# Two-layer model with GQA, MLA, differential attention and an RWKV scan

A Trainium2 kernel in Tile, and a series of changes to it. Each change is traced through the code, then its result is given.

`_run_layers` handles two layers, each with three attention branches and an RWKV branch, whose gated outputs are merged and projected. Python generators interleave the work: `beside` steps a leading generator and advances a filler at a given rate. During the scan, `rwkv_prepare` of the next group runs between steps of `rwkv_chunks`, using three `"B"` banks and a pool `cp2` in which most tags have one slot. Tile orders data and slot reuse by semaphores, and `tc.manual_schedule` keeps TensorE in written order around the scan. The `ada` vectors, 24 columns per layer, supply the shifts and scales for `make_xhat` and the gates for `gate_rows`.

## The inputs

The reference program's inputs, by name, type and shape:

~~~text
x: float32 [1, 512, 1024]
c: float32 [1, 1024]
ctx: float32 [1, 256, 1024]
c_ctx: float32 [1024]
ada_w: float32 [2, 1024, 3072]
ada_b: float32 [2, 3072]
in_w: float32 [2, 1024, 7840]
mla_q_norm: float32 [2, 256]
mla_w_uq: float32 [2, 256, 384]
mla_kv_norm: float32 [2, 128]
mla_w_ukv: float32 [2, 128, 512]
rwkv_mu: float32 [2, 2, 1024]
rwkv_w0: float32 [2, 2, 256]
rwkv_w_up: float32 [2, 2, 64, 256]
rwkv_a0: float32 [2, 2, 256]
rwkv_a_up: float32 [2, 2, 64, 256]
rwkv_k_k: float32 [2, 256]
rwkv_k_a: float32 [2, 256]
rwkv_r_k: float32 [2, 256]
rwkv_gn_w: float32 [2, 256]
rwkv_gn_b: float32 [2, 256]
gqa_q_norm: float32 [2, 64]
gqa_k_norm: float32 [2, 64]
diff_lambda: float32 [2, 4, 32]
diff_subln: float32 [2, 64]
merge_b: float32 [2, 4096]
branch_w: float32 [2, 4, 256, 1024]
out_w: float32 [2, 1024, 1024]
ln_g: float32 [2, 1024]
ln_b: float32 [2, 1024]
~~~

## The kernel

This version passes the check below. Parts that the changes do not touch are left out, as marked.

~~~python
import math
from contextlib import ExitStack
import numpy as np
import concourse.bass as bass
import concourse.tile as tile
from concourse import mybir
from concourse._compat import with_exitstack
F32 = mybir.dt.float32
F32R = mybir.dt.float32r
I32 = mybir.dt.int32
BF16 = mybir.dt.bfloat16
AF = mybir.ActivationFunctionType
ALU = mybir.AluOpType
AX = mybir.AxisListType
DEPTH = 2
D = 1024
CTX = 256
LAT = 512
T = CTX + LAT
NT = T // 128
NCT = CTX // 128
GRID_W = 64
MLA_SCALE = 96 ** -0.5
GQA_SCALE = 64 ** -0.5
DIFF_SCALE = 32 ** -0.5
HALF_DECAY = 0.5 * math.exp(-0.5)
ALPHA = (2 * DEPTH) ** 0.25
GN_EPS = 64e-5
WCOLS = 1152
WBUFS = 5
LEAD = (6, 1, 6)
RATE = (2.9, 1.8)
FILL = ((0.7, 0.65, 0.9), (0.5, 0.4, 0.5))
QN = 256
EB = 6
QB = 8
GC = 2
# ... lines 38 to 54 left out
def _offsets():
    off, o = {}, 0
    for n, c in _cols().items():
        off[n] = (o, len(c))
        o += 8 * len(c)
    return off, o
_PP = {}
# ... lines 62 to 66 left out
NPP = _o
_BC = {}
# ... lines 69 to 72 left out
NBC = _o
_BC_ATTN, _BC_RWKV = ("gqn", "gkn", "sub"), ("gnw", "gnb")
def _consts():
    c = {}
    row = np.repeat(np.arange(LAT // GRID_W), GRID_W).astype(np.float32)
    col = np.tile(np.arange(GRID_W), LAT // GRID_W).astype(np.float32)
# ... lines 79 to 88 left out
    for d in range(2):
# ... lines 90 to 93 left out
        for l in range(5):
# ... lines 95 to 101 left out
            side(f"lm{l}", np.tile(mm, (4, 1)))
    c["eye4"] = np.tile(np.eye(32), (4, 1))
    c["diag"] = np.kron(np.tile(np.eye(2), (2, 1)), np.ones((32, 32)))
    sm = np.ones((2 * GC, 65)); sm[:, 0] = 0
    c["sm0"] = np.tile(sm.reshape(1, 65 * 2 * GC), (128, 1))
# ... lines 107 to 113 left out
_ROPE = ("C64", "S64", "C32", "S32")
_ALWAYS = ("ident", "ones")
_MASKS = ("sm0", "sm1", "eye4", "diag", "gm") + tuple(f"lm{l}" for l in range(5))
# ... lines 117 to 128 left out
def _prep(inp):
# ... lines 130 to 164 left out
    return {k: np.ascontiguousarray(v) for k, v in f.items()}
def run(gen):
    while True:
        try:
            next(gen)
        except StopIteration as e:
            return e.value
def beside(first, second, rate):
    due = 0.0
    for w in first:
        due += rate * (1.0 if w is None else w)
        while due >= 1:
            due -= 1
            next(second, None)
class _Kernel:
    def __init__(self, ctx, tc, a, out, tap):
# ... lines 181 to 183 left out
        pool = lambda name, bufs=1, **k: ctx.enter_context(tc.tile_pool(name=name, bufs=bufs, **k))
# ... lines 185 to 195 left out
    def t(self, pool, shape, tag, dt=F32, bufs=None):
        self.n += 1
        k = {} if bufs is None else {"bufs": bufs}
        return pool.tile(shape, dt, tag=tag, name=f"{tag}_{self.n}", **k)
    def tap(self, name, ap):
        if self.tap_fn is not None:
            self.tap_fn(self, name, ap)
    def psum(self, **tags):
        st = ExitStack()
        self.ps = {}
        for k, (banks, bufs) in tags.items():
            self.ps[k] = (banks, st.enter_context(
                self.tc.tile_pool(name=f"ps{k}{self.n}", bufs=bufs, space=bass.MemoryType.PSUM)))
        return st
    def with_bank(self, gen, tag):
        while True:
            keep, self.ps["A"] = self.ps["A"], self.ps[tag]
# ... lines 213 to 219 left out
    def P(self, tag):
        banks, pool = self.ps[tag]
        return self.t(pool, [128, banks, 512] if banks > 1 else [128, 512], "ps")
# ... lines 223 to 232 left out
    def w_split(self, src, n, where=None, eng=None):
# ... lines 234 to 248 left out
        return hi, lo
    def mm3(self, outs, lh, ll, rh, rl, first, last):
        for p, (w, x) in enumerate(((lh, rh), (lh, rl), (ll, rh))):
            for o, s in outs:
                self.nc.tensor.matmul(o, lhsT=w, rhs=x[:, s] if s is not None else x,
                                      start=first and p == 0, stop=last and p == 2)
# ... lines 255 to 263 left out
    def load_consts(self):
# ... lines 265 to 275 left out
        nc.gpsimd.memset(self.cc, 0.0)
        nc.vector.tensor_tensor(out=self.cc[:, :16].rearrange("p (k c) -> p k c", c=2), in0=cc, in1=th, op=ALU.mult)
        self.sum4 = self.t(self.cp, [128, 2], "sum4")
        nc.vector.tensor_reduce(out=self.sum4, in_=self.ident.rearrange("p (g j) -> p j g", g=4)[:, :2], axis=AX.X, op=ALU.add)
        return vec
    def load_group(self, group, pool):
        lay, groups = _const_layout()
        o, n, names = groups[group]
        ct = self.t(pool, [128, n], "cst" + group, bufs=1)
        (self.nc.sync if group == "always" else self.nc.scalar).dma_start(out=ct, in_=self.a["cst"][:, o:o + n])
        for k in names:
            self.c[k] = ct[:, lay[k][1]:lay[k][1] + lay[k][2]]
    def load_masks(self, pool):
# ... lines 289 to 291 left out
        for i in range(0, n, 1024):
            raw = self.t(self.wp, [128, WCOLS], "wx", bufs=WBUFS)
            m = min(1024, n - i)
            self.nc.scalar.dma_start(out=raw[:, :m], in_=self.a["cst"][:, o + i:o + i + m])
# ... lines 296 to 298 left out
    def layer_vectors(self, l):
        nc = self.nc
        pp = self.t(self.cp, [128, NPP], "pp", bufs=2)
        nc.sync.dma_start(out=pp, in_=self.a["pp"][l])
        return {k: pp[:, o:o + w] for k, (o, w) in _PP.items()}
    def load_rows(self, l, names, pool):
        a, b = _BC[names[0]][0], sum(_BC[names[-1]])
        bc = self.t(pool, [128, b - a], "bc", bufs=1)
        self.nc.scalar.dma_start(out=bc, in_=self.a["bc"][l][a:b].partition_broadcast(128))
        self.bc = {k: bc[:, _BC[k][0] - a:sum(_BC[k]) - a] for k in names}
    def new_ada(self):
        return self.t(self.cp, [128, 24, 2], "ada", bufs=2)
    def ada(self, l, ad, pp, pool, blocks, ahead=None):
        nc = self.nc
        for b in blocks:
            ps = self.P("A")
            for q in range(4):
                c = (b * 4 + q) * 1024
                if ahead is None:
                    yield from self.take_w()
                    w = self.t(self.fp, [128, WCOLS], "wf", bufs=2) if self.fp is not None else self.t(self.wp, [128, WCOLS], "wx", bufs=WBUFS)
                else:
                    w = self.t(ahead[0], [128, 1024], "adaw", bufs=ahead[1])
                nc.sync.dma_start(out=w[:, :1024], in_=self.a["adaw"][l][:, c:c + 1024])
                for k in range(2):
                    i = 2 * q + k
                    nc.tensor.matmul(ps[32 * (i % 4):32 * (i % 4) + 32], lhsT=self.cc[:, 2 * i:2 * i + 32], rhs=w[:, k * 512:k * 512 + 512],
                                     start=i < 4, stop=i >= 4)
                self.wbusy = False
                yield
            row = self.t(pool, [128, 772], "E")
            nc.scalar.activation(out=row[:, :512], in_=ps, func=AF.Copy)
            ps = self.P("A")
            for j in range(4):
                nc.tensor.matmul(ps[:, 2 * j:2 * j + 2], lhsT=row[:, j * 128:(j + 1) * 128], rhs=self.sum4, start=True, stop=True)
            yield
            for j in range(4):
                jj = 4 * b + j
                nc.vector.tensor_scalar(out=ad[:, jj], in0=ps[:, 2 * j:2 * j + 2], scalar1=pp["ada_b"][:, jj:jj + 1],
                                        scalar2=1.0 if jj < 16 and jj % 2 == 0 else 0.0, op0=ALU.add, op1=ALU.add)
    def gate_rows(self, ad, seg):
        nc = self.nc
        g = self.t(self.hp, [128, 1024], f"gate{seg}", bufs=1)
        for h in range(2):
            ps = self.P("A")
            for k in range(4):
                nc.tensor.matmul(ps[:, k * 128:k * 128 + 128], lhsT=ad[:, 16 + 4 * h + k, seg:seg + 1].to_broadcast([128, 128]),
                                 rhs=self.ident, start=True, stop=True)
            nc.scalar.activation(out=g[:, 512 * h:512 * h + 512], in_=ps, func=AF.Copy)
        return g
    def normalise(self, x, eps, st=None, gain=None, shift=None):
        nc, v = self.nc, self.nc.vector
        if st is None:
            st = self.t(self.sp, [128, 2, 6], "lnst")
            for i in range(2):
                v.bn_stats(out=st[:, i], in_=x[:, 512 * i:512 * i + 512])
        m, r = self.layer_norm_stats(st, eps)
        if gain is None:
            nb = self.t(self.sp, [128, 1], "lnnb", bufs=4)
            v.scalar_tensor_tensor(out=nb, in0=m, scalar=-1.0, in1=r, op0=ALU.mult, op1=ALU.mult)
# ... lines 359 to 362 left out
    def normalise_all(self, xs, pool):
        nc, v = self.nc, self.nc.vector
        mv = self.t(pool, [128, NT, 2], "mv", bufs=1)
        for t, x in enumerate(xs):
            st = self.t(self.sp, [128, 2, 6], "lnst")
            for i in range(2):
# ... lines 369 to 373 left out
        v.scalar_tensor_tensor(out=nb, in0=mv[:, :, 0], scalar=-1.0, in1=r, op0=ALU.mult, op1=ALU.mult)
        for t, x in enumerate(xs):
            if t % 2:
                v.tensor_scalar(out=x, in0=x, scalar1=r[:, t:t + 1], scalar2=nb[:, t:t + 1], op0=ALU.mult, op1=ALU.add)
            else:
                nc.scalar.activation(out=x, in_=x, func=AF.Identity, scale=r[:, t:t + 1], bias=nb[:, t:t + 1])
    def make_xhat(self, d, xn, ad, mp):
        nc = self.nc
        m = self.t(mp, [128, T], "mt", bufs=3)
        for tt in self.parts(range(NT)):
            ps, w = self.tok_T(lambda t: xn[t][:, d * 128:(d + 1) * 128], 128, tt, "A")
            if tt[0] < NCT:
                nc.vector.tensor_scalar(out=m[:, w], in0=ps, scalar1=ad[:, 2 * d, 0:1],
                                        scalar2=ad[:, 2 * d + 1, 0:1], op0=ALU.mult, op1=ALU.add)
            else:
                nc.scalar.activation(out=m[:, w], in_=ps, func=AF.Identity, scale=ad[:, 2 * d, 1:2],
                                     bias=ad[:, 2 * d + 1, 1:2])
        out = []
        for _ in range(2):
            if self.xc is None:
                out.append(self.t(self.xp, [128, T], "xh", F32R))
            else:
                out.append((self.t(self.xc, [128, CTX], "xc", F32R), self.t(self.xp, [128, LAT], "xh", F32R)))
        for s in [slice(0, T)] if self.xc is None else [slice(0, CTX), slice(CTX, T)]:
            h, lo = (self.xtok(x, s) for x in out)
            if d % 2:
                nc.scalar.activation(out=h, in_=m[:, s], func=AF.Copy)
                nc.gpsimd.tensor_tensor(out=lo, in0=m[:, s], in1=h.bitcast(F32), op=ALU.subtract)
            else:
                nc.vector.tensor_copy(h, m[:, s])
                nc.vector.tensor_tensor(out=lo, in0=m[:, s], in1=h.bitcast(F32), op=ALU.subtract)
        self.xh.append(out[0])
        self.xl.append(out[1])
    @staticmethod
    def xtok(x, s):
        if not isinstance(x, tuple):
            return x[:, s]
        return x[0][:, s] if s.start < CTX else x[1][:, s.start - CTX:s.stop - CTX]
    def take_w(self):
        yield
        while self.wbusy:
            yield
        self.wbusy = True
    @staticmethod
    def cuts(mode):
        return {"even": [slice(0, 384), slice(384, T)], "seg": [slice(0, CTX), slice(CTX, T)], "lat": [slice(CTX, T)]}[mode]
# ... lines 420 to 483 left out
    def scr(self, n):
        return self.t(self.ep, [128, 772], "E")[:, :n]
    def rope(self, x, nh, n):
        v = self.nc.vector
        h = n // 2
        C = self.c[f"C{n}"].rearrange("p (t d) -> p t d", t=4)
        S = self.c[f"S{n}"].rearrange("p (t d) -> p t d", t=4)
# ... lines 491 to 498 left out
    def tok_T(self, src, n, toks, tag):
        ps = self.P(tag)
        for i, t in enumerate(toks):
            self.nc.tensor.transpose(ps[:n, i * 128:i * 128 + 128], src(t), self.ident)
        return ps[:n, :len(toks) * 128], slice(toks[0] * 128, (toks[-1] + 1) * 128)
    @staticmethod
    def parts(toks):
        return [p for p in ([t for t in toks if t < NCT], [t for t in toks if t >= NCT]) if p]
# ... lines 507 to 526 left out
    @staticmethod
    def halves(ap, like):
        return ap.rearrange("p (h c) -> p h c", h=2) if len(like.shape) == 3 else ap
    def scores(self, passes, t, den):
# ... lines 531 to 546 left out
    def values(self, es, den, tt, v2, O, col, split):
# ... lines 548 to 594 left out
        yield
    def attention(self, qt, O, operands, score, v2, split=True):
        units = [range(t, t + QN // 128) for t in range(qt[0], NT, QN // 128)]
        ops, es, at = [], [], dict(scored=0, units=0, valued=0)
        def first():
            for h in range(4):
                while h > at["scored"] + 1:
                    yield
                ops.append((yield from operands(h)))
# ... lines 604 to 661 left out
        def use(ps, s):
            nc.scalar.activation(out=sq[:, s], in_=ps, func=AF.Square)
            nc.scalar.activation(out=hi[:, s], in_=ps, func=AF.Copy, scale=gain)
            nc.vector.scalar_tensor_tensor(out=lo[:, s], in0=ps, scalar=gain, in1=hi[:, s].bitcast(F32),
                                           op0=ALU.mult, op1=ALU.subtract)
# ... lines 667 to 695 left out
        def use(t, o):
            o = o.rearrange("p (h c) -> p h c", h=4)
            nc.scalar.activation(out=Ks[:, t, :, :64], in_=o[..., :64], func=AF.Copy, scale=rk[:, t:t + 1])
            nc.scalar.activation(out=V2[:, t], in_=o[..., 64:], func=AF.Copy, scale=rk[:, t:t + 1])
# ... lines 700 to 704 left out
    def mla_attn(self, qt, O, Qs, Ks, V2):
        def operands(h):
            q, ql = yield from self.operand(lambda t: Qs[:, t, h * 96:(h + 1) * 96], 96, qt, "mla")
            k, kl = yield from self.operand(lambda t: Ks[:, t, h], 96, range(NT), "mla")
            return [(q, k, 96), (q, kl, 96), (ql, k, 96)]
        return self.attention(qt, O, operands, self.score, lambda k, h: V2[:, k, h], False)
    def score(self, op, t, den):
        return self.scores(op, t, den)
        yield
# ... lines 714 to 742 left out
        def use(t, o):
            nc.vector.tensor_copy(kr[:, t], o[:, 256:])
            nc.scalar.activation(out=Ks[:, t], in_=o[:, :128], func=AF.Copy)
            nc.scalar.activation(out=V2[:, t], in_=o[:, 128:256].rearrange("p (h d) -> p h d", h=2), func=AF.Copy)
# ... lines 747 to 818 left out
    def po(t):
        return 1 + 128 * t if t < NCT else 3 + 128 * t
    def shifted(self, l, name, idx, o, ctx=True):
        nc = self.nc
        raw = self.t(self.ep, [128, 772], "E")
        for a, b in ((0, 1), (257, 259), (771, 772)) if ctx else ((258, 259), (771, 772)):
            nc.gpsimd.memset(raw[:, a:b], 0.0)
        def use(ps, s):
            a = 1 if s.start == 0 else 259
            nc.scalar.activation(out=raw[:, a:a + s.stop - s.start], in_=ps, func=AF.Copy)
# ... lines 829 to 836 left out
    def rwkv_inputs(self, l):
        v, pp = self.nc.vector, self.pp
        small = lambda n, w: self.t(self.ip, [128, w], n)
        self.mu0 = small("mu0", 8)
        v.tensor_tensor(out=self.mu0, in0=pp["mup"], in1=pp["mun"], op=ALU.add)
        v.tensor_scalar(out=self.mu0, in0=self.mu0, scalar1=-1.0, scalar2=1.0, op0=ALU.mult, op1=ALU.add)
        self.hw0, self.ha0, self.c1, self.c2 = small("hw0", 4), small("ha0", 4), small("c1", 2), small("c2", 2)
        v.tensor_scalar(out=self.hw0, in0=pp["w0"], scalar1=0.5, scalar2=None, op0=ALU.mult)
        v.tensor_scalar(out=self.ha0, in0=pp["a0"], scalar1=0.5, scalar2=None, op0=ALU.mult)
        v.tensor_scalar(out=self.c2, in0=pp["ka"], scalar1=0.5, scalar2=None, op0=ALU.mult)
        v.tensor_scalar(out=self.c1, in0=self.c2, scalar1=-1.0, scalar2=1.0, op0=ALU.mult, op1=ALU.add)
        x = self.rin = {}
        self.hmb = self.t(self.cp, [128, 32], "hmb", bufs=1)
        v.tensor_scalar(out=self.hmb, in0=pp["mb"], scalar1=0.5, scalar2=None, op0=ALU.mult)
        self.nkk = small("nkk", 2)
        v.tensor_scalar(out=self.nkk, in0=pp["kk"], scalar1=-1.0, scalar2=None, op0=ALU.mult)
        self.bones = small("bones", 2)
        self.nc.gpsimd.memset(self.bones, 0.0)
        for h in range(2):
            self.nc.gpsimd.memset(self.bones[64 * h:64 * h + 64, h:h + 1], 1.0)
        self.krs = small("krs", 4 * NT)
        for n in "krv":
            x[n] = self.t(self.ip, [128, 2, 772], n)
        for n in ("wd", "ad"):
            x[n] = self.t(self.ip, [128, 772], n)
        for hp in range(2):
            for i, n in ((1, "k"), (0, "r"), (2, "v")):
                yield from self.shifted(l, f"{n}{hp}", 3 * hp + i, x[n][:, hp], n != "r" or l < DEPTH - 1)
                if n == "k":
                    self.key_norm(x["k"][:, hp], hp)
            if hp == 0:
                yield from self.shifted(l, "wd", 6, x["wd"])
                self.nc.scalar.activation(out=x["wd"], in_=x["wd"], func=AF.Tanh)
                yield from self.shifted(l, "ad", 7, x["ad"])
# ... lines 871 to 881 left out
    def rwkv_setup(self, l):
# ... lines 883 to 887 left out
        for n in ("wup", "aup"):
            self.lora[n] = self.t(self.rp, [128, 256], n, bufs=1)
            sc.dma_start(out=self.lora[n], in_=self.a[n][l])
        self.kkn = self.t(self.rp, [128, 2, 772], "kkn", bufs=1)
        for hp in range(2):
            for t in range(0, NT, 2):
                ps = self.P("B")
                for i in range(2):
                    nc.tensor.transpose(ps[:2, i * 128:i * 128 + 128], self.krs[:, 2 * (NT * hp + t + i):][:, :2], self.ident)
                rr = self.t(self.rp, [128, 256], "rr", bufs=1)[:2]
                sc.activation(out=rr, in_=ps[:2, :256], func=AF.Copy)
                ps = self.P("B")
                nc.tensor.matmul(ps[:, :256], lhsT=self.c["sel"][:2], rhs=rr, start=True, stop=True)
                s = slice(self.po(t), self.po(t) + 256)
                v.scalar_tensor_tensor(out=self.kkn[:, hp, s], in0=self.rin["k"][:, hp, s], scalar=self.nkk[:, hp:hp + 1],
                                       in1=ps[:, :256], op0=ALU.mult, op1=ALU.mult)
            yield
        self.YT = self.t(self.rp, [128, 2, T], "YT", bufs=1)
        self.ks = self.t(self.rp, [128, 2, 772], "ks", bufs=1)
    def rwkv_scan(self, l, need_ctx):
        yield from self.rwkv_setup(l)
        env = dict(need_ctx=need_ctx, ysum=set(), bsum=set())
        ng = T // (64 * GC)
        nc0 = CTX // (64 * GC)
        todo = list(zip(range(ng), list(range(nc0 - 1, -1, -1)) + list(range(ng - 1, nc0 - 1, -1))))
        S = self.t(self.cp2, [128, 4, 64], "S", bufs=2)
        self.nc.gpsimd.memset(S, 0.0)
        env["S"] = S
        st = {}
        yield from self.rwkv_prepare(env, todo[0], st)
        for n, gs in enumerate(todo):
            scan = self.rwkv_chunks(env, gs, st)
            st = {}
            prep = self.rwkv_prepare(env, todo[n + 1], st) if n + 1 < ng else iter(())
            for i, _ in enumerate(scan):
                if i % 2:
                    next(prep, None)
                yield
            yield from prep
    def rwkv_finish(self, l, Y, need_ctx):
        nc, v, sc, gp = self.nc, self.nc.vector, self.nc.scalar, self.nc.gpsimd
        toks = range(NT) if need_ctx else range(NCT, NT)
        pp, c = self.pp, self.c
        seg = ((1, 257, 0), (259, 771, 1))
        for hp in range(2):
            ks, r, vv, YT = self.ks[:, hp], self.rin["r"][:, hp], self.rin["v"][:, hp], self.YT[:, hp]
            for a, b, i in (seg if need_ctx else seg[1:]):
                psb = self.P("B")
                v.scalar_tensor_tensor(out=ks[:, a:b], in0=ks[:, a:b], scalar=pp["rk"][:, hp:hp + 1], in1=r[:, a:b],
                                       op0=ALU.mult, op1=ALU.mult)
                nc.tensor.matmul(psb[:, :b - a], lhsT=c["bones3"], rhs=ks[:, a:b], start=True, stop=True)
                v.tensor_tensor(out=ks[:, a:b], in0=vv[:, a:b], in1=psb[:, :b - a], op=ALU.mult)
            cs = slice(hp * 128, hp * 128 + 128)
            for tt in self.parts(toks):
                a, b, n, w = tt[0], tt[-1] + 1, 2 * len(tt), 128 * len(tt)
                psy, psk = self.P("B"), self.P("B")
                for i, t in enumerate(tt):
                    nc.tensor.transpose(psy[:, i * 128:i * 128 + 128], YT[:, t * 128:t * 128 + 128], self.ident)
                for i, t in enumerate(tt):
                    nc.tensor.transpose(psk[:, i * 128:i * 128 + 128], ks[:, self.po(t):self.po(t) + 128], self.ident)
                g3 = lambda ap: ap.rearrange("p (h d) -> p h d", d=64)
                bro = lambda ap: ap.unsqueeze(2).to_broadcast([128, n, 64])
                mean = self.t(self.sp, [128, n], "gmean")
                v.tensor_reduce(out=mean, in_=g3(psy[:, :w]), axis=AX.X, op=ALU.add)
                v.tensor_scalar(out=mean, in0=mean, scalar1=-1.0 / 64, scalar2=None, op0=ALU.mult)
                yc = YT[:, a * 128:b * 128]
                v.tensor_tensor(out=g3(yc), in0=g3(psy[:, :w]), in1=bro(mean), op=ALU.add)
                sq = self.kkn[:, hp, :w]
                sc.activation(out=sq, in_=yc, func=AF.Square)
                var = self.t(self.sp, [128, n], "gvar")
                v.tensor_reduce(out=var, in_=g3(sq), axis=AX.X, op=ALU.add)
                v.tensor_scalar(out=var, in0=var, scalar1=1.0 / 64, scalar2=GN_EPS, op0=ALU.mult, op1=ALU.add)
                rs = self.t(self.sp, [128, n], "grs")
                self.rsqrt(rs, var, [128, n])
                v.tensor_tensor(out=g3(yc), in0=g3(yc), in1=bro(rs), op=ALU.mult)
                row = lambda x: self.bc[x][:, cs].unsqueeze(1).to_broadcast([128, len(tt), 128])
                t3 = lambda ap: ap.rearrange("p (t c) -> p t c", t=len(tt))
                eng = v if hp == 1 else gp
                eng.tensor_tensor(out=t3(yc), in0=t3(yc), in1=row("gnw"), op=ALU.mult)
                eng.tensor_tensor(out=t3(yc), in0=t3(yc), in1=row("gnb"), op=ALU.add)
                v.tensor_tensor(out=Y[:, a:b, cs], in0=t3(yc), in1=t3(psk[:, :w]), op=ALU.add)
                yield
    def rwkv_prepare(self, env, gs, st):
        nc, v, sc, gp = self.nc, self.nc.vector, self.nc.scalar, self.nc.gpsimd
        c, rin = self.c, self.rin
        W = 64 * GC
        U = 2 * GC
        need_y = env["need_ctx"] or gs[0] * W >= CTX
        H = [slice(0, 64), slice(64, 128)]
        one = lambda shape, tag: self.t(self.cp2, [128, *shape], tag, bufs=1)
        tmp = lambda n: self.t(self.cp2, [128, 2 * GC * 65], "tmp", bufs=8)[:, :2 * GC * n].rearrange(
            "p (h c t) -> p h c t", h=2, c=GC)
        off = [self.po(g * W // 128) + (g * W) % 128 for g in gs]
        ch = lambda ap, d: ap[:, :, off[d]:off[d] + W].rearrange("p h (c t) -> p h c t", c=GC)
        spots = [(d, hp, i, (d * 2 + hp) * GC + i) for d in range(2) for hp in range(2) for i in range(GC)]
        place = lambda d, i: i if d == 0 else GC - 1 - i
        pss = [self.P("B") for _ in range(2)]
        for j, (n, x) in enumerate((("wup", "wd"), ("aup", "ad"))):
            for hp in range(2):
                for d in range(2):
                    o = (2 * j + hp) * W
                    nc.tensor.matmul(pss[d][:, o:o + W], lhsT=self.lora[n][H[d], hp * 128:hp * 128 + 128],
                                     rhs=rin[x][H[d], off[d]:off[d] + W], start=True, stop=True)
        lws, thas = [], []
        for d in range(2):
            pad, inc = 64 * d, slice(1 - d, 65 - d)
            pz = pss[d].rearrange("p (j h c t) -> p j h c t", j=2, h=2, c=GC)
            lw, tha = tmp(65), tmp(64)
            gp.memset(lw[:, :, :, pad:pad + 1], 0.0)
            for hp in range(2):
                col = 2 * d + hp
                sc.activation(out=lw[:, hp, :, inc], in_=pz[:, 0, hp], func=AF.Tanh, scale=0.5, bias=self.hw0[:, col:col + 1])
                sc.activation(out=tha[:, hp], in_=pz[:, 1, hp], func=AF.Tanh, scale=0.5, bias=self.ha0[:, col:col + 1])
            lws.append(lw)
            thas.append(tha)
        yield
        P = one([2, 2, GC, 65], "P")
        iPs = []
        for d in range(2):
            lw, inc = lws[d], slice(1 - d, 65 - d)
            sc.activation(out=lw[:, :, :, inc], in_=lw[:, :, :, inc], func=AF.Copy, bias=1.0)
            cum = tmp(65)
            f4 = lambda ap: ap.rearrange("p h c t -> p (h c t)")
            fl = lambda ap: f4(ap) if d == 0 else f4(ap)[:, ::-1]
            sm = c["sm0"] if d == 0 else c["sm1"][:, ::-1]
            v.tensor_tensor_scan(out=fl(cum), data0=sm, data1=fl(lw), initial=0.0, op0=ALU.mult, op1=ALU.add)
            sc.activation(out=P[:, d], in_=cum, func=AF.Exp, scale=-HALF_DECAY)
            iP = tmp(64)
            sc.activation(out=iP, in_=cum[:, :, :, inc], func=AF.Exp, scale=HALF_DECAY)
            iPs.append(iP)
        yield
        BKs = []
        for d, g in enumerate(gs):
            iP, tha, kkn = iPs[d], thas[d], ch(self.kkn, d)
            BK = self.t(self.cp2, [128, 2, GC, 3, 64], "BK", bufs=2)
            u = tmp(64)
            v.scalar_tensor_tensor(out=u, in0=tha, scalar=1.0, in1=kkn, op0=ALU.add, op1=ALU.mult)
            v.scalar_tensor_tensor(out=BK[:, :, :, 0], in0=u, scalar=-0.5, in1=iP, op0=ALU.mult, op1=ALU.mult)
            sc.activation(out=BK[:, :, :, 2], in_=BK[:, :, :, 0], func=AF.Copy)
            kd = tmp(64)
            for hp in range(2):
                sc.activation(out=kd[:, hp], in_=tha[:, hp], func=AF.Identity, scale=self.c2[:, hp:hp + 1], bias=self.c1[:, hp:hp + 1])
            v.tensor_tensor(out=kd, in0=kd, in1=ch(rin["k"], d), op=ALU.mult)
            v.tensor_tensor(out=BK[:, :, :, 1], in0=kd, in1=iP, op=ALU.mult)
            if need_y:
                if g in env["bsum"]:
                    gp.tensor_tensor(out=ch(self.ks, d), in0=ch(self.ks, d), in1=kd, op=ALU.add)
                else:
                    gp.tensor_copy(ch(self.ks, d), kd)
                    env["bsum"].add(g)
            BKs.append(BK)
        yield
        KR = one([2, 2, GC, 2, 64], "KR")
        for d in range(2):
            inc, exc = slice(1 - d, 65 - d), slice(d, 64 + d)
            v.tensor_tensor(out=KR[:, d, :, :, 0], in0=ch(self.kkn, d), in1=P[:, d, :, :, exc], op=ALU.mult)
            if need_y:
                v.tensor_tensor(out=KR[:, d, :, :, 1], in0=ch(rin["r"], d), in1=P[:, d, :, :, inc], op=ALU.mult)
        pe = one([GC, 2, 2], "pe")
        for d in range(2):
            for i in range(GC):
                gp.tensor_copy(pe[:, place(d, i), d], P[:, d, :, i, 64 * (1 - d)])
        yield
        G = [one([2, 2, GC, 128], f"G{h}") for h in range(2)]
        n = 128 if need_y else 64
        flat = lambda ap: ap.rearrange("p a b -> p (a b)")
        for d in range(2):
            ps = [self.P("B") for _ in range(2)]
            for hp in range(2):
                for i in range(GC):
                    o = (hp * GC + i) * 128
                    for h in range(2):
                        nc.tensor.matmul(ps[h][:, o:o + n], lhsT=flat(BKs[d][H[h], hp, i, h:h + 2]),
                                         rhs=flat(KR[H[h], d, hp, i])[:, :n], start=True, stop=True)
            gm = c["gm"][:, d * 128:d * 128 + n].unsqueeze(1).to_broadcast([128, U, n])
            for h in range(2):
                v.tensor_tensor(out=G[h][:, d].rearrange("p h c t -> p (h c) t")[:, :, :n],
                                in0=ps[h].rearrange("p (u t) -> p u t", u=U)[:, :, :n], in1=gm, op=ALU.mult)
            yield
        BT = [one([2, 2, GC, 64], f"BT{h}") for h in range(2)]
        ps = [self.P("B") for _ in range(2)]
        for d, hp, i, u in spots:
            for h in range(2):
                nc.tensor.transpose(ps[h][:, u * 64:u * 64 + 64], flat(BKs[d][H[h], hp, i, h:h + 2]), self.ident[H[h], H[h]])
        for h in range(2):
            sc.activation(out=BT[h].rearrange("p d h c t -> p (d h c t)"), in_=ps[h][:, :8 * 64], func=AF.Copy)
        yield
        SV = one([GC, 2, 2, 2, 64], "SV")
        for d in range(2):
            ps = self.P("B")
            for hp in range(2):
                x, o = rin["v"][:, hp, off[d]:off[d] + W], hp * 256
                nc.tensor.transpose(ps[:, o:o + 128], x, self.ident)
                for i in range(GC):
                    nc.tensor.matmul(ps[H[1 - i], o + 128:o + 256], lhsT=x[:, 64 * i:64 * i + 64], rhs=self.ident,
                                     start=True, stop=True)
            pv = ps.rearrange("p (h j c) -> p j h c", h=2, j=2)
            for h in range(2):
                turn = (h == 0) == (d == 0)
                sc.activation(out=SV[H[1 - h], :, d, :, h], in_=pv[H[1 - h], ::-1 if turn else 1, :, 64 * h:64 * h + 64],
                              func=AF.Copy)
        Gu = [x.rearrange("p d h c t -> p d (h c) t") for x in G]
        D = one([2, U, 32], "D")
        half = lambda: self.t(self.cp2, [128, 2, U, 32], "tmp4", bufs=3)
        lm = lambda n, rows=slice(0, 128): c[f"lm{n}"][rows].rearrange("p (d t) -> p d t", d=2).unsqueeze(2).to_broadcast(
            [rows.stop - rows.start, 2, U, 32])
        f4 = lambda ap: ap.rearrange("p d u t -> p (d u t)")
        B = [slice(32 * j, 32 * j + 32) for j in range(4)]
        for j in range(4):
# ... lines 1097 to 1099 left out
        N = 2 * U * 32
        units = [(d, u, (d * U + u) * 32) for d in range(2) for u in range(U)]
        for lev in range(1, 6):
            X = half()
            v.transpose(out=f4(X), in_=f4(D))
            ps = self.P("B")
            if lev < 5:
# ... lines 1107 to 1110 left out
                M = half()
                v.tensor_tensor(out=M, in0=ps[:, :N].rearrange("p (d u t) -> p d u t", d=2, u=U), in1=lm(lev), op=ALU.mult)
            else:
# ... lines 1114 to 1119 left out
                M = half()[:, 0]
                v.tensor_copy(M.rearrange("p u t -> p (u t)"), ps[:, :N // 2])
                Z = one([2, U, 64], "Z")
# ... lines 1123 to 1148 left out
        AV = one([GC, 2, 2, 64], "AV")
# ... lines 1150 to 1158 left out
    def rwkv_chunks(self, env, gs, st):
        nc, v, sc = self.nc, self.nc.vector, self.nc.scalar
        H = [slice(0, 64), slice(64, 128)]
        KR, G, BT, SV, AV, Z, pe, need_y = (st[k] for k in ("KR", "G", "BT", "SV", "AV", "Z", "pe", "need_y"))
        W = 64 * GC
# ... lines 1164 to 1219 left out
    def gate(self, th, g):
        self.nc.scalar.activation(out=th, in_=g, func=AF.Tanh, scale=0.5)
        self.nc.vector.scalar_tensor_tensor(out=th, in0=th, scalar=1.0, in1=g, op0=ALU.add, op1=ALU.mult)
    def out_gate(self, l, i, O, toks, pool):
        def use(t, g):
            th = self.t(pool, [128, 772 if pool is self.ep else 256], "E" if pool is self.ep else "oth")[:, :256]
            self.gate(th, g)
            self.nc.gpsimd.tensor_tensor(out=O[:, t], in0=O[:, t], in1=th, op=ALU.mult)
        yield from self.m_block(l, f"og{i}", toks, use)
    def late_gate(self, l, i, toks):
        def use(t, g):
            th = self.t(self.mp, [128, 256], "oth")
            self.gate(th, g)
            self.nc.scalar.dma_start(out=self.gg[t], in_=th)
        yield from self.m_block(l, f"og{i}", toks, use)
    def merge_gates(self, l, toks):
        base, n = toks[0] * 128, len(toks) * 128
        for i in range(4):
            for j in range(8):
                th = self.t(self.mp, [128, n], "mth", bufs=3)
                def use(pg, s):
                    self.nc.scalar.activation(out=th[:, s.start - base:s.stop - base], in_=pg, func=AF.Tanh, scale=0.5,
                                              bias=self.hmb[:, i * 8 + j:i * 8 + j + 1])
                yield from self.t_block(l, f"mg{i}_{j}", "even" if len(toks) == NT else "lat", use)
                self.nc.scalar.dma_start(out=self.gd[i * 8 + j][:, :n], in_=th)
# ... lines 1245 to 1320 left out
def _run_layers(K, only=None):
    nc, tc = K.nc, K.tc
    vec = K.load_consts()
    mk = lambda name, bufs=1: tc.tile_pool(name=name, bufs=bufs)
    ad = K.new_ada()
    xst, xct = ExitStack(), ExitStack()
    K.xp, K.xc = xst.enter_context(mk("xh0", 16)), None
    with mk("xn0") as xp0, K.psum(A=(1, 8)):
        xn = []
        for t in range(NT):
            x = K.t(xp0, [128, 1024], "xn", bufs=NT)
            nc.sync.dma_start(out=x, in_=K.a["xin"][t * 128:(t + 1) * 128])
            xn.append(x)
        K.normalise_all(xn, xp0)
        K.xh, K.xl = [], []
        for b in range(4):
            run(K.ada(0, ad, vec, xp0, [b], (xp0, 12)))
            for d in (2 * b, 2 * b + 1):
                K.make_xhat(d, xn, ad, xp0)
    for l in range(DEPTH):
        last = l == DEPTH - 1
        qt = range(NCT, NT) if last else range(NT)
        K.pp = vec
        O = {}
        newO = lambda: K.t(K.op, [128, NT, 256], "O")
        nxt = {}
        right = ExitStack()
        mkr = lambda name: right.enter_context(tc.tile_pool(name=name, bufs=1, side="right"))
        K.ip = mkr(f"ri{l}")
        def fill():
            yield from K.rwkv_inputs(l)
            if l == 0:
                yield from K.ada(0, ad, vec, K.ep, range(4, 6))
            if not last:
                nxt["vec"] = K.layer_vectors(l + 1)
                nxt["ad"] = K.new_ada()
                yield from K.ada(l + 1, nxt["ad"], nxt["vec"], K.ep, range(4))
            for i in (2, 0):
                while i not in ready:
                    yield
                yield from K.out_gate(l, i, O[i], qt, K.ep)
        ready = set()
        with mk(f"qk{l}", QB) as K.qp, mk(f"ep{l}", EB) as K.ep, mk(f"at{l}") as K.ap, \
                mk(f"wf{l}") as K.fp, K.psum(S=(2, 2), T=(1, 2), F=(1, 1), O=(1, 1)):
            K.ps["A"] = K.ps["T"]
            K.load_group("rope", K.ap)
            K.load_rows(l, _BC_ATTN, K.ap)
            filler = K.with_bank(fill(), "F")
            def free():
                while K.wbusy:
                    next(filler, None)
            Qg = K.gq_proj(l, qt)
            Kg, Vg, kr = K.gkv_proj(l)
            O[2] = newO()
            beside(K.gqa_attn(qt, O[2], Qg, Kg, Vg), filler, FILL[l][0])
            free()
            ready.add(2)
            m = K.mla_proj(l, qt, kr)
            O[0] = newO()
            beside(K.mla_attn(qt, O[0], *m), filler, FILL[l][1])
            free()
            ready.add(0)
            dd = K.diff_proj(l, qt)
            O[3] = newO()
            beside(K.diff_attn(l, qt, O[3], *dd), filler, FILL[l][2])
            run(filler)
        for i in (0, 2, 3):
            K.tap(f"o{i}_{l}", O[i])
        if only == "attn":
            return
        K.fp = None
        left = ExitStack()
        xct.close()
        K.rp = mkr(f"rw{l}")
        scan_only = ExitStack()
        K.cp2 = scan_only.enter_context(tc.tile_pool(name=f"rs{l}", bufs=1, side="right"))
        def urgent(gen):
            at = 0
            while True:
                with tc.high_priority():
                    tc.cur_priority = at
                    more = next(gen, 0) != 0
                    at = tc.cur_priority
                if not more:
                    return
                yield
        with K.psum(A=(1, 2), B=(1, 3), C=(1, 2), Y=(1, 1)):
            with mk(f"gt{l}") as K.mp:
                def gates():
                    yield from K.out_gate(l, 3, O[3], qt, K.mp)
                    yield from K.late_gate(l, 1, qt)
                    yield from K.merge_gates(l, qt)
                rest = gates()
                with tc.manual_schedule(engines={mybir.EngineType.PE}):
                    for _ in range(LEAD[2]):
                        next(rest)
                    beside(urgent(K.rwkv_scan(l, not last)), rest, RATE[l])
                    scan_only.close()
                    run(rest)
            yp = left.enter_context(mk(f"y{l}"))
            y = [K.t(yp, [128, len(qt) * 128], f"y{j}") for j in range(8)]
            with mk(f"mg{l}") as K.mp:
                O[1] = K.t(K.mp, [128, NT, 256], "O1")
                def merges():
                    for i in (0, 2, 3):
                        yield from K.merge(l, i, O[i], qt, y, i == 0)
                rest = merges()
                beside(urgent(K.rwkv_finish(l, O[1], not last)), rest, 1.0)
                right.close()
                K.hp = mkr(f"h{l}")
                h = {}
# ... lines 1432 to 1438 left out
                nc.scalar.dma_start(out=b, in_=K.a["lnb"][l].partition_broadcast(128))
                gates_ = {s: K.gate_rows(ad, s) for s in ((1,) if last else (0, 1))}
                for t in qt:
                    gt = K.t(K.mp, [128, 256], "gt", bufs=6)
                    nc.sync.dma_start(out=gt, in_=K.gg[t])
                    nc.vector.tensor_tensor(out=O[1][:, t], in0=O[1][:, t], in1=gt, op=ALU.mult)
                K.tap(f"o1_{l}", O[1])
                run(rest)
                if last:
                    ws = [K.out_weights(l, 0, mkr(f"ow0{l}"))]
                run(K.merge(l, 1, O[1], qt, y, False))
        with K.psum(A=(1, 8)):
            ys = K.out_operands(y, len(qt) * 128)
            if not last:
                ws = [K.out_weights(l, 0, mkr(f"ow0{l}"))]
            left.close()
            xn = dict(h)
            def first(t, st):
                K.normalise(h[t], 1e-5, st, g, b)
                nc.sync.dma_start(out=K.out[(t - NCT) * 128:(t - NCT + 1) * 128] if last else
                                  K.xs[t * 128:(t + 1) * 128], in_=h[t])
            def second(t):
                if not last:
                    K.normalise(h[t], 1e-6)
            with mk(f"ow{l}") as owp:
                ws.append(K.out_weights(l, 1, owp))
                K.out_proj(ys, ws, qt, gates_, h, first, second)
            if not last:
                vec, ad = nxt["vec"], nxt["ad"]
                K.xh, K.xl = [], []
                xst.close()
                K.xp = xst.enter_context(mk(f"xh{l + 1}", 16))
                K.xc = xct.enter_context(mk(f"xc{l + 1}", 16)) if l + 1 == DEPTH - 1 else None
                with mk(f"xn{l}") as xp:
                    more = K.ada(l + 1, ad, vec, xp, range(4, 6))
                    for _ in range(LEAD[0]):
                        next(more)
                    for d in range(8):
                        K.make_xhat(d, xn, ad, xp)
                        for _ in range(LEAD[1]):
                            next(more, None)
                    run(more)
        right.close()
    xst.close()
@with_exitstack
def tile_kernel(ctx, tc, a, out, tap=None, only=None):
    K = _Kernel(ctx, tc, a, out, tap)
    _run_layers(K, only)
def kernel(**inputs):
    import concourse.bacc as _bacc
    import concourse.tile as _tile
    from concourse.bass_utils import run_bass_kernel_spmd as _run
    arrays = _prep(inputs)
    nc = _bacc.Bacc("TRN2", target_bir_lowering=False, num_devices=1)
    a = {k: nc.dram_tensor(f"in_{k}_dram", v.shape, F32, kind="ExternalInput").ap() for k, v in arrays.items()}
    out = nc.dram_tensor("out_0_dram", (LAT, D), F32, kind="ExternalOutput").ap()
    with _tile.TileContext(nc) as tc:
        tile_kernel(tc, a, out)
    r = _run(nc, [{f"in_{k}_dram": v for k, v in arrays.items()}], core_ids=[0])
    return r.results[0]["out_0_dram"].reshape(1, LAT, D)
~~~

## The check

Each version is built for the chip and then run in the instruction-level simulator with its race detector on. The run must end, and the outputs must be finite and agree with the reference within bounds. A version can fail by a data race (a PSUM bank conflict among them), a semaphore race, a deadlock, NaN or inf, wrong values, a read of memory that it has not written, or a refusal by the build. The simulator fills memory that was never written with NaN and refuses most reads of bytes that still belong to an earlier tile. Tile gives a tile its slot at its first write; tiles of one tag take their slots in the order in which the code first writes them, while other ready work may be reordered; a deadlock over slots is found when the kernel is built.

## Change 1, to the kernel above

~~~diff
--- before.py
+++ after.py
@@ -1015,6 +1015,10 @@
             iP = tmp(64)
             sc.activation(out=iP, in_=cum[:, :, :, inc], func=AF.Exp, scale=HALF_DECAY)
             iPs.append(iP)
+        pe = one([GC, 2, 2], "pe")
+        for d in range(2):
+            for i in range(GC):
+                gp.tensor_copy(pe[:, place(d, i), d], P[:, d, :, i, 64 * (1 - d)])
         yield
         BKs = []
         for d, g in enumerate(gs):
~~~

An additional block in `rwkv_prepare` allocates a `pe` tile and fills it from `P` right after the exponentials, while the existing `pe` block after `KR` stays. Two things are to be checked: whether each tile of tag `"pe"`, with its one slot, can be given that slot while `rwkv_chunks` of the previous group still reads its own, and whether the `pe` that `rwkv_chunks` receives is fully written.

`one` passes `bufs=1`, so tag `"pe"` has one slot, and each prepare now writes two tiles of it by four `gp.tensor_copy` calls each. The early tile waits for the previous group's `pe` to lose its last reader in `rwkv_chunks`. The later tile then waits only for the early tile's four copies. Between the two blocks stand the `BK` and `KR` steps, which issue no TensorE instruction, and `rwkv_chunks` of the previous group needs no tile of the new `pe`. Its reads can therefore finish and free the slot, as the block after `KR` already needs in the kernel above. The early copies also hold `P`, but the next `P` is written beside the following `rwkv_chunks`, after this one is exhausted. No circle closes.

The tile is `[GC, 2, 2]`, eight elements per partition. For each `d`, `place(d, i)` takes both 0 and 1, and each copy writes two elements, so four copies fill all eight. Their sources are indices 64 and 0 of `P`, whose 65 columns the `Exp` into `P[:, d]` has filled for both `d`. The second block rebinds `pe` to an equally complete tile.

Verdict: it passes the check.

Result: the version passed the check.

## Change 2, to the kernel above

~~~diff
--- before.py
+++ after.py
@@ -919,11 +919,10 @@
             scan = self.rwkv_chunks(env, gs, st)
             st = {}
             prep = self.rwkv_prepare(env, todo[n + 1], st) if n + 1 < ng else iter(())
-            for i, _ in enumerate(scan):
-                if i % 2:
-                    next(prep, None)
+            live = [scan, prep]
+            while live:
+                live = [x for x in live if next(x, 0) != 0]
                 yield
-            yield from prep
     def rwkv_finish(self, l, Y, need_ctx):
         nc, v, sc, gp = self.nc, self.nc.vector, self.nc.scalar, self.nc.gpsimd
         toks = range(NT) if need_ctx else range(NCT, NT)
@@ -981,6 +980,20 @@
         ch = lambda ap, d: ap[:, :, off[d]:off[d] + W].rearrange("p h (c t) -> p h c t", c=GC)
         spots = [(d, hp, i, (d * 2 + hp) * GC + i) for d in range(2) for hp in range(2) for i in range(GC)]
         place = lambda d, i: i if d == 0 else GC - 1 - i
+        SV = one([GC, 2, 2, 2, 64], "SV")
+        for d in range(2):
+            ps = self.P("B")
+            for hp in range(2):
+                x, o = rin["v"][:, hp, off[d]:off[d] + W], hp * 256
+                nc.tensor.transpose(ps[:, o:o + 128], x, self.ident)
+                for i in range(GC):
+                    nc.tensor.matmul(ps[H[1 - i], o + 128:o + 256], lhsT=x[:, 64 * i:64 * i + 64], rhs=self.ident,
+                                     start=True, stop=True)
+            pv = ps.rearrange("p (h j c) -> p j h c", h=2, j=2)
+            for h in range(2):
+                turn = (h == 0) == (d == 0)
+                sc.activation(out=SV[H[1 - h], :, d, :, h], in_=pv[H[1 - h], ::-1 if turn else 1, :, 64 * h:64 * h + 64],
+                              func=AF.Copy)
         pss = [self.P("B") for _ in range(2)]
         for j, (n, x) in enumerate((("wup", "wd"), ("aup", "ad"))):
             for hp in range(2):
~~~

`rwkv_scan` now alternates `scan` and `prep` step for step, and `rwkv_prepare` gains an `SV` block at its start beside the existing one. Two things are to be checked: whether the early `SV` write gets its one slot without needing TensorE instructions queued behind the `"B"` banks it holds, and whether the `live` loop exhausts both generators before the next `rwkv_chunks` reads `st`.

`live = [scan, prep]` issues one step of `rwkv_chunks` and then the whole first step of the next `rwkv_prepare`. That step now writes two `"B"` tiles for the early `SV`, one per `d`, and then `pss[0]`, which fills all three banks. The next lora matmul, for `pss[1]`, needs a fourth.

The first two banks are released only after the `sc.activation` calls into the early `SV`. Tag `"SV"` has `bufs=1`, and its slot belongs to the `SV` that `rwkv_chunks` took from `st` for its two chunks. Only its first step has been issued; its remaining uses of that tile depend on TensorE work written after the `pss[1]` matmul. `tc.manual_schedule` keeps TensorE in written order. So the matmul waits for a bank, the bank for the activation, the activation for the slot, and the slot for TensorE work behind the matmul.

A yielded `None` differs from 0 and an exhausted generator returns 0, so `live` would empty only after both end, and `st` would be complete. The circle in group 1 stops the build.

Verdict: it deadlocks.

Result: the version deadlocked.

~~~text
DeadlockException: Deadlock detected!
Tile hmb_2291_13778 (needed by I-13779, InstTensorScalarPtr from kernel.py::850) is waiting for a slot of tag 'hmb' of pool 'cst' (bufs=1); all of that tag's slots are held by hmb_180_897.
Tile SV_1271_6532 (needed by I-6540, InstActivation from kernel.py::995) is waiting for a slot of tag 'SV' of pool 'rs0' (bufs=1); all of that tag's slots are held by SV_1222_5951.
Tile ps_1275_6552 (needed by I-6554, InstMatmult from kernel.py::1002) is waiting for a slot of tag 'ps' of pool 'psB1124' (bufs=3); all of that tag's slots are held by ps_1272_6533, ps_1273_6542, ps_1274_6551.
Tile wx_1326_6874 (needed by I-6877, InstActivation from kernel.py::245) is waiting for a slot of tag 'wx' of pool 'w' (bufs=5); all of that tag's slots are held by wx_1281_6576, wx_1282_6577, wx_1306_6732, wx_1307_6733, wx_1325_6873.
[cut]
~~~

## Change 3, to the kernel above

~~~diff
--- before.py
+++ after.py
@@ -311,20 +311,18 @@
     def ada(self, l, ad, pp, pool, blocks, ahead=None):
         nc = self.nc
         for b in blocks:
+            if ahead is None:
+                yield from self.ada_sums(l, ad, pp, b)
+                continue
             ps = self.P("A")
             for q in range(4):
                 c = (b * 4 + q) * 1024
-                if ahead is None:
-                    yield from self.take_w()
-                    w = self.t(self.fp, [128, WCOLS], "wf", bufs=2) if self.fp is not None else self.t(self.wp, [128, WCOLS], "wx", bufs=WBUFS)
-                else:
-                    w = self.t(ahead[0], [128, 1024], "adaw", bufs=ahead[1])
-                nc.sync.dma_start(out=w[:, :1024], in_=self.a["adaw"][l][:, c:c + 1024])
+                w = self.t(ahead[0], [128, 1024], "adaw", bufs=ahead[1])
+                nc.sync.dma_start(out=w, in_=self.a["adaw"][l][:, c:c + 1024])
                 for k in range(2):
                     i = 2 * q + k
                     nc.tensor.matmul(ps[32 * (i % 4):32 * (i % 4) + 32], lhsT=self.cc[:, 2 * i:2 * i + 32], rhs=w[:, k * 512:k * 512 + 512],
                                      start=i < 4, stop=i >= 4)
-                self.wbusy = False
                 yield
             row = self.t(pool, [128, 772], "E")
             nc.scalar.activation(out=row[:, :512], in_=ps, func=AF.Copy)
@@ -332,10 +330,37 @@
             for j in range(4):
                 nc.tensor.matmul(ps[:, 2 * j:2 * j + 2], lhsT=row[:, j * 128:(j + 1) * 128], rhs=self.sum4, start=True, stop=True)
             yield
-            for j in range(4):
-                jj = 4 * b + j
-                nc.vector.tensor_scalar(out=ad[:, jj], in0=ps[:, 2 * j:2 * j + 2], scalar1=pp["ada_b"][:, jj:jj + 1],
-                                        scalar2=1.0 if jj < 16 and jj % 2 == 0 else 0.0, op0=ALU.add, op1=ALU.add)
+            self.ada_out(ad, pp, b, ps)
+    def ada_out(self, ad, pp, b, ps):
+        for j in range(4):
+            jj = 4 * b + j
+            self.nc.vector.tensor_scalar(out=ad[:, jj], in0=ps[:, 2 * j:2 * j + 2], scalar1=pp["ada_b"][:, jj:jj + 1],
+                                         scalar2=1.0 if jj < 16 and jj % 2 == 0 else 0.0, op0=ALU.add, op1=ALU.add)
+    def ada_sums(self, l, ad, pp, b):
+        nc = self.nc
+        acc = self.t(self.ap, [128, 2, 512], "adac", bufs=1)
+        for q in range(4):
+            c = (b * 4 + q) * 1024
+            yield from self.take_w()
+            w = self.t(self.fp, [128, WCOLS], "wf", bufs=2)
+            nc.sync.dma_start(out=w[:, :1024], in_=self.a["adaw"][l][:, c:c + 1024])
+            for k in range(2):
+                i = 2 * q + k
+                for s in range(2):
+                    x, f = w[:, k * 512:k * 512 + 512], self.cc[:, 2 * i + s:2 * i + s + 1]
+                    if i == 0:
+                        nc.vector.tensor_scalar(out=acc[:, s], in0=x, scalar1=f, scalar2=None, op0=ALU.mult)
+                    else:
+                        nc.vector.scalar_tensor_tensor(out=acc[:, s], in0=x, scalar=f, in1=acc[:, s], op0=ALU.mult, op1=ALU.add)
+            self.wbusy = False
+            yield
+        ps = self.P("A")
+        for j in range(4):
+            for s in range(2):
+                nc.tensor.matmul(ps[:, 2 * j + s:2 * j + s + 1], lhsT=acc[:, s, j * 128:(j + 1) * 128], rhs=self.c["ones"],
+                                 start=True, stop=True)
+        yield
+        self.ada_out(ad, pp, b, ps)
     def gate_rows(self, ad, seg):
         nc = self.nc
         g = self.t(self.hp, [128, 1024], f"gate{seg}", bufs=1)
@@ -1395,14 +1420,10 @@
         scan_only = ExitStack()
         K.cp2 = scan_only.enter_context(tc.tile_pool(name=f"rs{l}", bufs=1, side="right"))
         def urgent(gen):
-            at = 0
             while True:
                 with tc.high_priority():
-                    tc.cur_priority = at
-                    more = next(gen, 0) != 0
-                    at = tc.cur_priority
-                if not more:
-                    return
+                    if next(gen, 0) == 0:
+                        return
                 yield
         with K.psum(A=(1, 2), B=(1, 3), C=(1, 2), Y=(1, 1)):
             with mk(f"gt{l}") as K.mp:
@@ -1470,14 +1491,8 @@
                 K.xp = xst.enter_context(mk(f"xh{l + 1}", 16))
                 K.xc = xct.enter_context(mk(f"xc{l + 1}", 16)) if l + 1 == DEPTH - 1 else None
                 with mk(f"xn{l}") as xp:
-                    more = K.ada(l + 1, ad, vec, xp, range(4, 6))
-                    for _ in range(LEAD[0]):
-                        next(more)
                     for d in range(8):
                         K.make_xhat(d, xn, ad, xp)
-                        for _ in range(LEAD[1]):
-                            next(more, None)
-                    run(more)
         right.close()
     xst.close()
 @with_exitstack
~~~

Without `ahead`, `ada` now forms its sums on VectorE in `ada_sums`; `urgent` no longer carries `cur_priority` between steps, and the `ada` call for blocks 4 and 5 beside `make_xhat` is removed. Two things are to be checked: whether `urgent`'s priorities let all of `rwkv_scan` and `rwkv_finish` be scheduled, and whether every column of `ad` that `gate_rows` reads is written in each layer.

`urgent` steps its generator by `next(gen, 0)`; a yielded `None` is not 0, so it returns only when the generator is exhausted, and every step of `rwkv_scan` and `rwkv_finish` is issued. Dropping `at` alters priorities alone. Priority chooses among ready instructions, while slots of a tag still go out in written order and `tc.manual_schedule` still fixes TensorE in the scan. No wait is added there.

`ada` writes column `jj = 4 * b + j`, so blocks 0 to 3 give columns 0 to 15 and blocks 4 and 5 give 16 to 23. Layer 0's `ad` gets both parts, the second from `if l == 0:` in `fill`. For layer 1, `fill` computes `range(4)` into `nxt["ad"]`, and the removed call beside `make_xhat` was what wrote `range(4, 6)`. In layer 1 the condition `l == 0` is false. `gate_rows(ad, 1)` then passes `ad[:, 16 + 4 * h + k, seg:seg + 1]` to its matmuls: columns 16 to 23, never written. The simulator meets unwritten memory there.

Verdict: it reads memory that it has not written, or goes out of bounds.

Result: the version read memory that it had not written, or went out of bounds.

~~~text
RuntimeError: Attempt to read data for sbuf tensor ada_665_3140 (id: 398) accessed memory that's uninitialized
~~~

## Change 4, to the kernel above

~~~diff
--- before.py
+++ after.py
@@ -311,20 +311,18 @@
     def ada(self, l, ad, pp, pool, blocks, ahead=None):
         nc = self.nc
         for b in blocks:
+            if ahead is None:
+                yield from self.ada_sums(l, ad, pp, b)
+                continue
             ps = self.P("A")
             for q in range(4):
                 c = (b * 4 + q) * 1024
-                if ahead is None:
-                    yield from self.take_w()
-                    w = self.t(self.fp, [128, WCOLS], "wf", bufs=2) if self.fp is not None else self.t(self.wp, [128, WCOLS], "wx", bufs=WBUFS)
-                else:
-                    w = self.t(ahead[0], [128, 1024], "adaw", bufs=ahead[1])
-                nc.sync.dma_start(out=w[:, :1024], in_=self.a["adaw"][l][:, c:c + 1024])
+                w = self.t(ahead[0], [128, 1024], "adaw", bufs=ahead[1])
+                nc.sync.dma_start(out=w, in_=self.a["adaw"][l][:, c:c + 1024])
                 for k in range(2):
                     i = 2 * q + k
                     nc.tensor.matmul(ps[32 * (i % 4):32 * (i % 4) + 32], lhsT=self.cc[:, 2 * i:2 * i + 32], rhs=w[:, k * 512:k * 512 + 512],
                                      start=i < 4, stop=i >= 4)
-                self.wbusy = False
                 yield
             row = self.t(pool, [128, 772], "E")
             nc.scalar.activation(out=row[:, :512], in_=ps, func=AF.Copy)
@@ -332,10 +330,37 @@
             for j in range(4):
                 nc.tensor.matmul(ps[:, 2 * j:2 * j + 2], lhsT=row[:, j * 128:(j + 1) * 128], rhs=self.sum4, start=True, stop=True)
             yield
-            for j in range(4):
-                jj = 4 * b + j
-                nc.vector.tensor_scalar(out=ad[:, jj], in0=ps[:, 2 * j:2 * j + 2], scalar1=pp["ada_b"][:, jj:jj + 1],
-                                        scalar2=1.0 if jj < 16 and jj % 2 == 0 else 0.0, op0=ALU.add, op1=ALU.add)
+            self.ada_out(ad, pp, b, ps)
+    def ada_out(self, ad, pp, b, ps):
+        for j in range(4):
+            jj = 4 * b + j
+            self.nc.vector.tensor_scalar(out=ad[:, jj], in0=ps[:, 2 * j:2 * j + 2], scalar1=pp["ada_b"][:, jj:jj + 1],
+                                         scalar2=1.0 if jj < 16 and jj % 2 == 0 else 0.0, op0=ALU.add, op1=ALU.add)
+    def ada_sums(self, l, ad, pp, b):
+        nc = self.nc
+        acc = self.t(self.ap, [128, 2, 512], "adac", bufs=1)
+        for q in range(4):
+            c = (b * 4 + q) * 1024
+            yield from self.take_w()
+            w = self.t(self.fp, [128, WCOLS], "wf", bufs=2)
+            nc.sync.dma_start(out=w[:, :1024], in_=self.a["adaw"][l][:, c:c + 1024])
+            for k in range(2):
+                i = 2 * q + k
+                for s in range(2):
+                    x, f = w[:, k * 512:k * 512 + 512], self.cc[:, 2 * i + s:2 * i + s + 1]
+                    if i == 0:
+                        nc.vector.tensor_scalar(out=acc[:, s], in0=x, scalar1=f, scalar2=None, op0=ALU.mult)
+                    else:
+                        nc.vector.scalar_tensor_tensor(out=acc[:, s], in0=x, scalar=f, in1=acc[:, s], op0=ALU.mult, op1=ALU.add)
+            self.wbusy = False
+            yield
+        ps = self.P("A")
+        for j in range(4):
+            for s in range(2):
+                nc.tensor.matmul(ps[:, 2 * j + s:2 * j + s + 1], lhsT=acc[:, s, j * 128:(j + 1) * 128], rhs=self.c["ones"],
+                                 start=True, stop=True)
+        yield
+        self.ada_out(ad, pp, b, ps)
     def gate_rows(self, ad, seg):
         nc = self.nc
         g = self.t(self.hp, [128, 1024], f"gate{seg}", bufs=1)
@@ -1349,8 +1374,7 @@
         K.ip = mkr(f"ri{l}")
         def fill():
             yield from K.rwkv_inputs(l)
-            if l == 0:
-                yield from K.ada(0, ad, vec, K.ep, range(4, 6))
+            yield from K.ada(l, ad, vec, K.ep, range(4, 6))
             if not last:
                 nxt["vec"] = K.layer_vectors(l + 1)
                 nxt["ad"] = K.new_ada()
@@ -1470,14 +1494,8 @@
                 K.xp = xst.enter_context(mk(f"xh{l + 1}", 16))
                 K.xc = xct.enter_context(mk(f"xc{l + 1}", 16)) if l + 1 == DEPTH - 1 else None
                 with mk(f"xn{l}") as xp:
-                    more = K.ada(l + 1, ad, vec, xp, range(4, 6))
-                    for _ in range(LEAD[0]):
-                        next(more)
                     for d in range(8):
                         K.make_xhat(d, xn, ad, xp)
-                        for _ in range(LEAD[1]):
-                            next(more, None)
-                    run(more)
         right.close()
     xst.close()
 @with_exitstack
~~~

Without `ahead`, `ada` now sums on VectorE in `ada_sums`, and blocks 4 and 5 are computed in `fill` for every layer instead of beside `make_xhat`. Two things are to be checked: whether `acc`, in its one `"adac"` slot, holds each segment's complete sum when the matmuls with `ones` read it, and whether `fill` writes columns 16 to 23 of the right `ad` before `gate_rows` reads them.

In `ada_sums`, `i = 2 * q + k` runs from 0 to 7. At `i == 0`, `tensor_scalar` overwrites `acc[:, s]`; the other seven products are added in place, with factors from columns `2 * i + s`, 0 to 15, all written in `cc`. The eight matmuls read `acc` after these sixteen operations, and Tile orders them by that data dependence. Each writes its own column `2 * j + s` with `start=True, stop=True`. The Trainium skill's page "PSUM — Partial Sum Buffer" says `first_mm` clears bits and not data, so columns sharing the bank survive. The next block's `acc` gets the single slot once these matmuls have read the old one.

`fill` calls `K.ada(l, ad, vec, K.ep, range(4, 6))`, and `4 * b + j` gives columns 16 to 23. In layer 0 `ad` is the first tile. Before layer 1, `vec, ad = nxt["vec"], nxt["ad"]` rebinds it to the tile whose columns 0 to 15 the earlier `fill` wrote with `range(4)`. `run(filler)` exhausts `fill` before `gate_rows` is called, so all 24 columns are written in both layers.

Verdict: it passes the check.

Result: the version passed the check.
